# A change to a kernel

A Trainium2 kernel in raw Bass. Each change is traced through the code before it is run; then its result is given, and at the end why.

## The inputs

From the reference program:

~~~python
D_MODEL = 1024
BATCH = 1
SEQ = 512
DEPTH = 1
EPS = 1e-6
N_SUB = 3
D_FF = 2816
CHUNK = 64
HG_HEADS = 4
HG_DK = 128
HG_DV = 128
HG_QK = HG_HEADS * HG_DK
HG_WIDTH = HG_HEADS * HG_DV
GLA_HEADS = 4
GLA_DK = 64
GLA_DV = 128
GLA_K = GLA_HEADS * GLA_DK
GLA_V = GLA_HEADS * GLA_DV
GLA_RANK = 16
GLA_NORMALIZER = 16.0
IN_SPLITS = (HG_QK, HG_QK, HG_WIDTH, HG_WIDTH,
             GLA_K, GLA_K, GLA_V, GLA_V, GLA_RANK,
             D_MODEL, D_MODEL)
IN_WIDTH = sum(IN_SPLITS)
IN_OFFSETS = tuple(int(o) for o in np.cumsum(IN_SPLITS)[:-1])
kernel_name = 'hybrid_hgrn2_gla_macaron_adaln'
_drawn_inputs = setup_inputs
def setup_inputs(seed: int = 0) -> dict:
    key = jax.random.key(seed)
    ks = jax.random.split(key, 20)
    D = D_MODEL
    def w(k, shape, fan_in, s=1.0):
        return jax.random.normal(k, shape, jnp.float32) * (s * fan_in ** -0.5)
    return {
        'x': jax.random.normal(ks[0], (BATCH, SEQ, D), jnp.float32),
        'c': jax.random.normal(ks[1], (BATCH, D), jnp.float32),
        'w_ada': w(ks[2], (DEPTH, D, N_SUB * 3 * D), D, 0.5),
        'b_ada': 0.02 * jax.random.normal(ks[3], (DEPTH, N_SUB * 3 * D), jnp.float32),
        'norm_gains': 1.0 + 0.02 * jax.random.normal(ks[4], (DEPTH, N_SUB, D), jnp.float32),
        'ffn1_w_in': w(ks[5], (DEPTH, D, 2 * D_FF), D),
        'ffn1_w_down': w(ks[6], (DEPTH, D_FF, D), D_FF),
        'w_in_mix': w(ks[7], (DEPTH, D, IN_WIDTH), D),
        'w_gk_up': w(ks[8], (DEPTH, GLA_RANK, GLA_K), GLA_RANK),
        'b_gk_up': 0.1 * jax.random.normal(ks[9], (DEPTH, GLA_K), jnp.float32),
        'lb_logits': 0.5 * jax.random.normal(ks[10], (DEPTH + 1, HG_QK), jnp.float32),
        'hg_norm': 1.0 + 0.02 * jax.random.normal(ks[11], (DEPTH, HG_DV), jnp.float32),
        'gla_norm': 1.0 + 0.02 * jax.random.normal(ks[12], (DEPTH, GLA_DV), jnp.float32),
        'w_up_hg': w(ks[13], (DEPTH, HG_WIDTH, D), HG_WIDTH),
        'w_up_gla': w(ks[14], (DEPTH, GLA_V, D), GLA_V),
        'w_out': w(ks[15], (DEPTH, D, D), D),
        'ffn2_w_in': w(ks[16], (DEPTH, D, 2 * D_FF), D),
        'ffn2_w_down': w(ks[17], (DEPTH, D_FF, D), D_FF),
        'final_norm': 1.0 + 0.02 * jax.random.normal(ks[18], (D,), jnp.float32),
    }
def setup_inputs(seed=0):
    import zlib
    import numpy as np
    out = dict(_drawn_inputs(seed))
    spreads = {}
    factors = {'b_ada': 3.137,
     'norm_gains': 8.0,
     'b_gk_up': 8.0,
     'lb_logits': 8.0,
     'hg_norm': 8.0,
     'gla_norm': 8.0,
     'final_norm': 2.906}
    for name, (base, spread) in spreads.items():
        noise = np.random.default_rng([zlib.crc32(name.encode()), seed]).standard_normal(out[name].shape)
        drawn = base * np.exp(spread * noise) if base else spread * noise
        out[name] = __import__('jax').numpy.asarray(drawn.astype(out[name].dtype))
    for name, factor in factors.items():
        out[name] = (out[name] * factor).astype(out[name].dtype)
    return out
~~~

## The kernel

This version passes the check below. Parts that the changes do not touch are left out, as marked.

~~~python
import concourse.bass as bass
from concourse import mybir
def trunk_program(nc, x, c, w_ada, b_ada, norm_gains, ffn1_w_in, ffn1_w_down, w_in_mix, w_gk_up, b_gk_up,
                  lb_logits, hg_norm, gla_norm, w_up_hg, w_up_gla, w_out, ffn2_w_in, ffn2_w_down,
                  final_norm, out):
    F32, F32R, BF16, I8 = mybir.dt.float32, mybir.dt.float32r, mybir.dt.bfloat16, mybir.dt.int8
    ACT, ALU = mybir.ActivationFunctionType, mybir.AluOpType
    ds = bass.ds
    P = 128
    T = x.shape[1]
    D = x.shape[2]
    DB = D // P
    TT = T // P
    FF = ffn1_w_down.shape[1]
    FB = FF // P
    CW = 256
    NP = FF // CW
    CHUNK = 64
    NC = T // CHUNK
    HEADS = 4
    EPS = 1e-6
    UNIT = DB * CW
    AW = 512
    LN_FLOOR = 2.0 ** -63
    xv = x[0]
    ada = w_ada[0]
    widths = (512, 512, 512, 512, 256, 256, 512, 512, 16, D, D)
    at = [sum(widths[:i]) for i in range(len(widths))]
    HQ, HF, HI, HG, GQ, GK, GV, GG, GLOW, RHG, RGLA = at
    N_F1IN = 0
    N_F1DOWN = N_F1IN + 2 * NP
    N_MIX = N_F1DOWN + 12
    MIX = [("hf", HF, 0), ("hq", HQ, 0), ("vh", HI, 0), ("gh", HG, 0), ("hf", HF, 1), ("hq", HQ, 1),
           ("vh", HI, 1), ("gh", HG, 1), ("low", GLOW, 0), ("gk", GK, 0), ("gq", GQ, 0), ("vg", GV, 0),
           ("gg", GG, 0), ("vg", GV, 1), ("gg", GG, 1)]
    N_END = N_MIX + len(MIX)
    N_OUT = N_END + 12
    N_F2IN = N_OUT + 4
    N_F2DOWN = N_F2IN + 2 * NP
    N_UNITS = N_F2DOWN + 12
# ... lines 41 to 43 left out
    RANK = 16
    from contextlib import ExitStack
    ctx = ExitStack()
    with ctx:
        def sb(name, shape, dt=F32):
            return ctx.enter_context(nc.sbuf_tensor(name, shape, dt))
        def sem(name):
            return ctx.enter_context(nc.semaphore(name))
        X = sb("X", [P, DB, T])
        RAW = [sb(f"RAW{s}", [P, UNIT]) for s in range(2)]
        WH = [sb(f"WH{s}", [P, UNIT], F32R) for s in range(2)]
        WL = [sb(f"WL{s}", [P, UNIT], F32R) for s in range(2)]
        S = sb("S", [P, T])
        PT = sb("PT", [P, 124])
        PST = sb("PST", [124, P])
        MOD = sb("MOD", [P, 9 * DB])
        AV = sb("AV", [P, 4, DB])
        GATE = sb("GATE", [P, 3, DB])
        COND = sb("COND", [P, DB])
        IDENT = sb("IDENT", [P, P])
        ONES = sb("ONES", [P, P])
        MASKF = sb("MASKF", [P, 64])
        MASK = sb("MASK", [P, 6, 64], I8)
        MASKD = sb("MASKD", [P, P], I8)
        RST = sb("RST", [P, T], BF16)
# ... lines 69 to 71 left out
        EPST = sb("EPST", [P, 1])
        LB = sb("LB", [P, HEADS])
        OML = sb("OML", [P, HEADS])
        LBD = sb("LBD", [P, HEADS])
        GT = sb("GT", [P, 2, NC])
        FT = sb("FT", [P, 2, NC])
        GKW = sb("GKW", [RANK, 256])
        H_BYTES = DB * T * 4
        ARENA = 106496
        arena = sb("arena", [P, (ARENA + 2 * H_BYTES) // 4])
        base = arena_offset(nc, arena)
        def place(name, shape, offset, dt=F32):
            return nc.alloc_sbuf_tensor_at(name, shape, dt, offset=base + offset)
        HO = ARENA
        HH = place("HH", [P, DB, T], HO, F32R)
        HL = place("HL", [P, DB, T], HO + H_BYTES, F32R)
        OUTT = place("OUTT", [P, TT, D], HO)
        UH = place("UH", [P, FB, T], 0, F32R)
        UL = place("UL", [P, FB, T], FB * T * 4, F32R)
        NT = 2 * FB * T * 4 - 8192
        TN = place("TN", [P, 2, T], NT)
        HFULL = place("HFULL", [P, 2, T], NT + 4096)
        SG = place("SG", [P, 2, T], 2 * FB * T * 4)
        RMS = place("RMS", [P, T], 2 * FB * T * 4)
        ADAW = [place(f"ADAW{s}", [P, 2, AW], 94208 + 4096 * s) for s in range(2)]
        YF = [place(f"YF{s}", [P, T], 94208 + 2048 * s) for s in range(2)]
        ACC = place("ACC", [P, AW], 102400)
        ADA0 = place("ADA0", [P, 4, DB, AW], 0)
        XST = place("XST", [P, TT, D], 65536)
        ACC0 = place("ACC0", [P, 4, AW], NT)
        QHG = place("QHG", [P, HEADS, T], 0)
        KHG = place("KHG", [P, HEADS, T], 8192)
        CHG = place("CHG", [P, HEADS, T], 16384)
        VHG = place("VHG", [P, TT, 512], 24576)
        QGL = place("QGL", [P, 2, T], 32768)
        KGL = place("KGL", [P, 2, T], 36864)
        CGL = place("CGL", [P, 2, T], 40960)
        VGL = place("VGL", [P, TT, 512], 45056)
        GO = place("GO", [P, 2 * HEADS, T], 53248)
        KP = place("KP", [P, 6, T], 69632)
        SC = place("SC", [P, TT * 640], 81920)
        QP = place("QP", [P, 6, T // 2], 92160)
        QU = place("QU", [P, T], 98304)
        KL = place("KL", [P, T], 100352)
        W256 = place("W256", [P, T], 102400)
        W512 = place("W512", [P, T], 104448)
        YH = [place("YHh", [P, HEADS, T], 8192, F32R), place("YHg", [P, HEADS, T], 0, F32R)]
        YL = [place("YLh", [P, HEADS, T], 16384, F32R), place("YLg", [P, HEADS, T], 24576, F32R)]
        MH = place("MH", [P, DB, T], 53248, F32R)
        ML = place("ML", [P, DB, T], 69632, F32R)
        RG = [place(f"RG{s}", [P, 2, T], 86016 + 4096 * s) for s in range(2)]
        PS = ctx.enter_context(nc.psum_tensor("PS", [P, 8, 512], F32))
        PC_C, PC_BADA, PC_GAIN, PC_FINAL, PC_HGN, PC_GLN, PC_BGK, PC_LB = 0, 8, 80, 104, 112, 113, 114, 116
        raw_in = [sem("raw_in0"), sem("raw_in1")]
        unit_hi = sem("unit_hi")
        unit_lo = sem("unit_lo")
        unit_done = sem("unit_done")
        small_in, x_in, ada0_in, gkw_in = sem("small_in"), sem("x_in"), [sem(f"ada0_in{j}") for j in range(8)], sem("gkw_in")
        ada_in = [sem(f"ada_in{s}") for s in range(2)]
        consts, constd = sem("consts"), sem("constd")
        small_t, small_ready, cond_ready, lb_ready = sem("small_t"), sem("small_ready"), sem("cond_ready"), sem("lb_ready")
        ada_acc, ada_red, mod_ready = sem("ada_acc"), sem("ada_red"), sem("mod_ready")
        xt_done, xready = sem("xt_done"), sem("xready")
        sq_ready, sacc = sem("sq_ready"), sem("sacc")
        ssq_done, v_ready, r_ready, x_ln, x_rms = sem("ssq_done"), sem("v_ready"), sem("r_ready"), sem("x_ln"), sem("x_rms")
        av_ready, t_ready, h_hi, h_lo = sem("av_ready"), sem("t_ready"), sem("h_hi"), sem("h_lo")
# ... lines 138 to 149 left out
        LEVELS = [64, 32, 16, 8, 4, 2]
        def slot(n):
            return n % 2
        def raw_count(n):
            return 16 * (n // 2 + 1)
        def blocks(ap, size):
            return ap.rearrange("p (n b) -> p n b", b=size)
        PREPS = [dict(q=QHG[:, h, :], k=KHG[:, h, :], c=CHG[:, h, :]) for h in range(HEADS)] + \
                [dict(q=QGL[:, g, :], k=KGL[:, g, :], c=CGL[:, g, :]) for g in range(2)]
        PREP_NEEDS = [2, 2, 6, 6, 11, 11]
        V_NEEDS = [3, 3, 7, 7, 12, 12, 14, 14]
        G_NEEDS = [4, 4, 8, 8, 13, 13, 15, 15]
        def prep_of(a):
            return a if a < HEADS else HEADS + (a - HEADS) // 2
        def rows_of(a):
            return slice(0, P) if a < HEADS else slice(64 * (a % 2), 64 * (a % 2) + 64)
        def before_prep(p):
            return {1: 0, 2: 1, 3: 2, 4: 3, 5: 5}[p]
        def norm_in(a):
            if a < HEADS:
                return CHG[:, a, :], KHG[:, a, :]
            return QHG[:, a - HEADS, :], VHG[:, a - HEADS, :]
        STAGES_AT = [(29, 30, 31, 33, 39), (41, 45, 46, 48, 51), (60, 61, 62, 65, 70), (77, 80, 83, 85, 88),
                     (95, 96, 97, 101, 109), (103, 104, 105, 111, 116), (114, 115, 117, 119, 126),
                     (120, 121, 122, 128, 131)]
        GK_AT = 79
        ORDER = ("E0 E1 a0 b0 E2 V0 A0 E3 a1 Q0 b1 T0 E4 U0 V1 A1 Q1 E5 T1 a2 U1 b2 E6 V2 A2 E7 Q2 a3 T2 b3 U2 E8 "
                 "V3 G0 G1 A3 E9 Q3 a4 T3 E10 b4 U3 V4 A4 E11 V5 A5 E12 Q4 a5 T4 b5 U4 Q5 E13 V6 T5 A6 U5 V7 A7 "
                 "E14 Q6 T6 U6 Q7 T7 U7").split()
        def mix_banks(j):
            return (2, 3) if j % 2 == 0 else (0, 1)
# ... lines 181 to 189 left out
        def _(sp):
            def load(n, nslot, dst_cols, src, wait=None):
                if wait is not None:
                    sp.wait_ge(unit_lo, wait)
                sp.dma_start(dst_cols, src).then_inc(raw_in[nslot], 16)
            def cols(w, col, kb0=0, nk=DB, width=CW):
                return w.rearrange("(k p) n -> p k n", p=P)[:, kb0:kb0 + nk, col] if not isinstance(col, int) \
                    else w.rearrange("(k p) n -> p k n", p=P)[:, kb0:kb0 + nk, col:col + width]
            def raw(n, nk=DB, width=CW):
                return RAW[slot(n)][:, 0:nk * width].rearrange("p (k c) -> p k c", c=width)
            for t in range(TT):
# ... lines 201 to 209 left out
            def load_ada(acc, col):
                for j in range(4):
                    sp.wait_ge(ada_acc, acc + 2 * j - 2)
                    sp.dma_start(ADAW[j % 2][:, :, :], ada_rows[:, 2 * j:2 * j + 2, col]).then_inc(ada_in[j % 2], 16)
# ... lines 214 to 217 left out
            def load_down(base_n, i, w, last=False):
                for q in range(2):
                    for piece, (kb0, nk) in enumerate(((0, 8), (8, 8), (16, FB - 16))):
                        n = base_n + 3 * q + piece
                        load(n, slot(n), raw(n, nk), cols(w, ds(2 * CW * i + q * CW, CW), kb0, nk), 6 * i + n - 1)
# ... lines 223 to 261 left out
        def raw_value(n, i_term=0):
            extra = 0
            for q in range(4):
                u = N_END + 3 * q + 2
                if u <= n and slot(u) == slot(n):
                    extra += 1
            return 16 * (n // 2 + 1 + extra) + i_term
# ... lines 269 to 273 left out
            def done(ins):
                cn[0] += 1
                ins.then_inc(consts, 1)
# ... lines 277 to 330 left out
        def _(pe):
            mm = nc.tensor.matmul
            def weights(n, width=CW):
                hi = WH[slot(n)][:, :].rearrange("p (k c) -> p k c", c=width)
                lo = WL[slot(n)][:, :].rearrange("p (k c) -> p k c", c=width)
                return hi, lo
            def three(ps, whi, wlo, ahi, alo, start, stop):
                mm(ps, whi, ahi, start=start, stop=False)
                mm(ps, whi, alo, start=False, stop=False)
                return mm(ps, wlo, ahi, start=False, stop=stop)
            def unit(n, value, banks, ahi, alo, kb0=0, nk=DB, first=True, last=True, wait_h=None,
                     width=CW, before=None):
                pe.wait_ge(unit_lo, value)
                whi, wlo = weights(n, width)
                for k in range(nk):
                    if before is not None:
                        before(k)
                    if wait_h is not None:
                        pe.wait_ge(h_lo, wait_h + k + 1)
                    for m in range(max(width // P, 1)):
                        w = slice(m * P, min((m + 1) * P, width))
                        rows = w.stop - w.start
                        ins = three(PS[0:rows, banks[m], :], whi[:, k, w], wlo[:, k, w], ahi[:, kb0 + k, :],
                                    alo[:, kb0 + k, :], first and k == 0, last and k == nk - 1)
                ins.then_inc(unit_done, 1)
            def unit_v(n, banks, before):
                pe.wait_ge(unit_lo, n + 1)
                whi, wlo = weights(n)
                for t in range(TT):
                    ps = PS[:, banks[t // 2], (t % 2) * CW:(t % 2 + 1) * CW]
                    tok = slice(t * P, (t + 1) * P)
                    for k in range(DB):
                        if k % 4 == 0:
                            before(2 * t + k // 4)
                        mm(ps, HH[:, k, tok], whi[:, k, :], start=k == 0, stop=False)
                        mm(ps, HL[:, k, tok], whi[:, k, :], start=False, stop=False)
                        ins = mm(ps, HH[:, k, tok], wlo[:, k, :], start=False, stop=k == DB - 1)
                ins.then_inc(unit_done, 1)
            def sum_squares(g):
                pe.wait_ge(sacc, 9 * g + 9)
                mm(PS[:, 7, :], ONES[:, :], S[:, :], start=True, stop=True).then_inc(ssq_done, 1)
            pe.wait_ge(consts, 7)
            pe.wait_ge(small_in, 16 * 8)
# ... lines 374 to 382 left out
            for piece in range(4):
                pe.wait_ge(ada_acc, DB * (piece + 1))
                for m in range(4):
                    ins = mm(PS[:, 6, 4 * piece + m:4 * piece + m + 1], ACC0[:, piece, m * P:(m + 1) * P],
                             ONES[:, 0:1], start=True, stop=True)
                ins.then_inc(ada_red, 1)
            def ada_reduce(acc, mod):
                pe.wait_ge(ada_acc, acc)
                pe.wait_ge(mod_ready, mod)
                for m in range(4):
                    ins = mm(PS[:, 6, m:m + 1], ACC[:, m * P:(m + 1) * P], ONES[:, 0:1], start=True, stop=True)
                ins.then_inc(ada_red, 1)
            def ada_reduce_at(at, acc, mod):
                def go(k):
                    if k == at:
                        ada_reduce(acc, mod)
                return go
            def swiglu_in(base_n, which, count, with_ada):
                with pe.Fori(0, count) as i:
                    for half in range(2):
                        n = base_n + half
                        if half == 0:
                            pe.wait_ge(silu_done, 1 + NP * which + i)
                        else:
                            pe.wait_ge(umul_done, 1 + NP * which + i)
                        unit(n, 2 * i + n + 1, (2 * half, 2 * half + 1), HH, HL, wait_h=2 * DB * which if half == 0 else None,
                             before=ada_reduce_at(5, 5 * DB + DB * i, 4 + i) if with_ada and half == 1 else None)
            def down_pair(n0, q, value0, x_value, which, prologue=None):
                banks = (2 * q, 2 * q + 1)
                pe.wait_ge(xready, x_value)
                for piece, (kb0, nk) in enumerate(((0, 8), (8, 8), (16, FB - 16))):
                    if piece == 2:
                        pe.wait_ge(u_lo, 1 + NP * (which + 1))
                        pe.wait_ge(u_hi, NP * (which + 1))
                    unit(n0 + piece, value0 + piece, banks, UH, UL, kb0, nk, first=piece == 0, last=piece == 2)
                    if piece == 0 and prologue is not None:
                        prologue()
            swiglu_in(N_F1IN, 0, NP, True)
# ... lines 421 to 446 left out
            def score_diagonal(a):
                p, r = prep_of(a), rows_of(a)
                q, k = PREPS[p]["q"], PREPS[p]["k"]
                pe.wait_ge(near_done, 6 * a + 4)
                for t in range(TT):
                    tok = slice(t * P, (t + 1) * P)
                    ins = mm(PS[:, 5, tok], k[r, tok], q[r, tok], start=True, stop=True)
                ins.then_inc(score_done, 1)
# ... lines 455 to 471 left out
            def head_out(a):
                pe.wait_ge(mix_evac, V_NEEDS[a])
                pe.wait_ge(evac_v, a + 1)
                pe.wait_ge(evac_a, 2 * a + 2)
                if a:
                    pe.wait_ge(rs_ln, a)
                vv, hv = (VHG, a) if a < HEADS else (VGL, a - HEADS)
                for s in range(TT):
                    ins = mm(PS[:, 7, s * P:T], vv[:, s, hv * P:(hv + 1) * P], SC[:, s * T + s * P:(s + 1) * T],
                             start=s == 0, stop=s == TT - 1)
                ins.then_inc(pv_done, 1)
            def head_norm(a):
                pe.wait_ge(sq_o, a + 1)
                pe.wait_ge(og_done, a + 1)
                mm(PS[:, 7, :], ONES[:, :], norm_in(a)[0], start=True, stop=True).then_inc(n_done, 1)
            def gk_up():
                pe.wait_ge(gkw_in, 16)
                pe.wait_ge(mix_evac, mix_at["low", 0] + 1)
                pe.wait_ge(evac_a, 2 * HEADS - 3)
                pe.wait_ge(rs_ln, HEADS - 1)
                for g in range(2):
                    ins = mm(PS[:, 6 + g, :], GKW[:, g * P:(g + 1) * P], S[0:RANK, :], start=True, stop=True)
                ins.then_inc(gk_mm, 1)
# ... lines 495 to 525 left out
            for pair in range(DB // 2):
# ... lines 527 to 537 left out
                pe.wait_ge(merge, 1 + 3 * pair)
                pe.wait_ge(unit_lo, n + 3)
                whi, wlo = weights(n + 2)
                for br in range(2):
                    for k in range(HEADS):
                        for m in range(2):
                            w = slice(m * P, (m + 1) * P)
                            ins = three(PS[:, 4 + 2 * br + m, :], whi[:, HEADS * br + k, w], wlo[:, HEADS * br + k, w],
                                        YH[br][:, k, :], YL[br][:, k, :], k == 0, k == HEADS - 1)
                ins.then_inc(unit_done, 1)
            def merged(k):
                if k % 2 == 0:
                    pe.wait_ge(m_lo, 2 + k // 2)
                    pe.wait_ge(m_hi, 1 + k // 2)
            pe.wait_ge(sig_done, 9)
            with pe.Fori(0, 2) as i:
                for q in range(2):
                    n = N_OUT + q
                    pe.wait_ge(xready, 16 + 4 * i + 2 * q - 2)
                    unit(n, 2 * i + n + 1, (2 * q, 2 * q + 1), MH, ML, before=merged)
            sum_squares(2)
            swiglu_in(N_F2IN, 1, NP, False)
            pe.wait_ge(u_lo, 2 * NP)
            pe.wait_ge(u_hi, 2 * NP - 1)
            pe.wait_ge(silu_done, 1 + 2 * NP)
            def untranspose(b0):
                def go():
                    for b in (b0, b0 + 1):
                        pe.wait_ge(fin_y, b + 1)
                        if b >= 2:
                            pe.wait_ge(fin_ev, b - 1)
                        for t in range(TT):
                            ins = nc.tensor.transpose(PS[:, 4 + b % 2, t * P:(t + 1) * P],
                                                      YF[b % 2][:, t * P:(t + 1) * P], IDENT[:, :])
                        ins.then_inc(fin_t, 1)
                return go
# ... lines 574 to 584 left out
        def _(act):
            A = nc.scalar.activation
            chain = [0]
            def self_wait(ins):
                chain[0] += 1
                ins.then_inc(act_self, 1)
                act.wait_ge(act_self, chain[0])
# ... lines 592 to 594 left out
            def split_hi(n, raw_val, done_val=None, size=UNIT):
                act.wait_ge(raw_in[slot(n)], raw_val)
                if done_val is not None:
                    act.wait_ge(unit_done, done_val)
                A(WH[slot(n)][:, 0:size], RAW[slot(n)][:, 0:size], ACT.Copy).then_inc(unit_hi, 1)
            def down_size(piece):
                return (UNIT, UNIT, (FB - 16) * CW)[piece]
            def square(b, x_val, sq_free, ap=None):
                act.wait_ge(xready, x_val)
                act.wait_ge(sacc, sq_free)
                A(SG[:, b % 2, :], ap, ACT.Square).then_inc(sq_ready, 1)
            def rms(g):
                act.wait_ge(ssq_done, g + 1)
                A(RMS[:, :], PS[:, 7, :], ACT.Ln, bias=EPST[:, 0:1], scale=1.0 / D).then_inc(x_ln, 1)
                act.wait_ge(x_ln, g + 1)
                A(RMS[:, :], RMS[:, :], ACT.Exp, scale=-0.5).then_inc(x_rms, 1)
            def norm_blocks(g):
                act.wait_ge(av_ready, g + 1)
                for b in range(DB):
                    act.wait_ge(t_ready, DB * g + b + 1)
                    if b >= 2:
                        act.wait_ge(h_lo, DB * g + b - 1)
                    a, sh = AV[:, g, b:b + 1], MOD[:, 3 * DB * g + b:3 * DB * g + b + 1]
                    A(HFULL[:, b % 2, :], TN[:, b % 2, :], ACT.Identity, bias=sh, scale=a)
                    A(HH[:, b, :], TN[:, b % 2, :], ACT.Identity, bias=sh, scale=a).then_inc(h_hi, 1)
            tables = [""]
            def exp_ln_tables():
                if tables[0] != "exp_ln":
                    nc.scalar.preload_act_table_set("natural_log_exp_and_others")
                tables[0] = "exp_ln"
            def silu_tables():
                nc.scalar.preload_act_table_set("silu_and_others")
                tables[0] = "silu"
# ... lines 628 to 642 left out
            def swiglu_in(base_n, which, count, stop_split=False):
                with act.Fori(0, count) as i:
                    n = base_n
                    act.wait_ge(unit_done, 2 * i + n + 1)
                    act.wait_ge(u_lo, 1 + NP * which + i)
                    A(SG[:, :, :], PS[:, 0:2, :], ACT.Silu).then_inc(silu_done, 1)
                    split_hi(n + 2, 16 * i + raw_value(n + 2), 2 * i + n + 1)
                    split_hi(n + 3, 16 * i + raw_value(n + 3), 2 * i + n + 2)
                    act.wait_ge(umul_done, 1 + NP * which + i + 1)
                    A(UH[:, ds(2 * i, 2), :], SG[:, :, :], ACT.Copy).then_inc(u_hi, 1)
            swiglu_in(N_F1IN, 0, NP)
            def down(base_n, i, x0, sacc0, last=False, final=False):
                for q in range(2):
                    for piece in range(3):
                        n = base_n + 3 * q + piece
                        if piece < 2 and not (last and q == 1 and piece == 1):
                            split_hi(n + 2, 16 * 3 * i + raw_value(n + 2), 6 * i + n + 1,
                                     UNIT if q == 1 and piece == 1 else down_size((piece + 2) % 3))
                    for m in range(2):
                        b = 2 * q + m
                        if isinstance(i, int):
                            blk = X[:, 4 * i + b, :]
                        else:
                            blk = X[:, ds(4 * i + b, 1), :].rearrange("p a t -> p (a t)")
                        square(b, x0 + 4 * i + b + 1, sacc0 + 4 * i + b, blk)
                        if final:
                            g = 4 * i + b
                            if g >= 2:
                                act.wait_ge(fin_t, g - 1)
                            A(YF[g % 2][:, :], blk, ACT.Copy, scale=PT[:, PC_FINAL + g:PC_FINAL + g + 1]).then_inc(fin_y, 1)
                            if g >= 2:
                                final_copy(g - 2)
                    if not (last and q == 1):
                        split_hi(n + 2, 16 * 3 * i + raw_value(n + 2), 6 * i + n + 1)
            def final_copy(b):
                act.wait_ge(fin_t, b + 1)
                A(OUTT[:, :, b * P:(b + 1) * P], PS[:, 4 + b % 2, :].rearrange("p (t f) -> p t f", f=P), ACT.Copy)\
                    .then_inc(fin_ev, 1)
# ... lines 681 to 713 left out
            def unit_size(n):
                return DB * RANK if n == N_MIX + mix_at["low", 0] else UNIT
# ... lines 716 to 729 left out
            def near_factors(p):
                exp_ln_tables()
                act.wait_ge(diffs, 12 * p + 6)
                A(QP[:, :, :], QP[:, :, :], ACT.Exp).then_inc(exps, 1)
                for l, B in enumerate(LEVELS):
                    act.wait_ge(diffs, 12 * p + 7 + l)
                    kk = blocks(KP[:, l, :], B)[:, :, 0:B // 2]
                    A(kk, kk, ACT.Exp).then_inc(exps, 1)
            def copy_far(a):
                act.wait_ge(score_done, 6 * a + 5)
                act.wait_ge(evac_v, a + 1)
                diag = SC[:, :].rearrange("p (i x) -> p i x", x=5 * P)
                A(diag[0:64, :, 64:P], PS[0:64, 6, 0:256].rearrange("p (i x) -> p i x", x=64), ACT.Copy)
                A(SC[:, :].rearrange("p (i x) -> p i x", x=2 * T + 2 * P)[:, :, P:2 * P],
                  PS[:, 6, 256:512].rearrange("p (i x) -> p i x", x=P), ACT.Copy).then_inc(evac_a, 1)
                act.wait_ge(score_done, 6 * a + 6)
                A(SC[:, 0:2 * T].rearrange("p (i x) -> p i x", x=T)[:, :, T // 2:T],
                  PS[:, 4, :].rearrange("p (i x) -> p i x", x=T // 2), ACT.Copy).then_inc(evac_a, 1)
            def squares(a):
                act.wait_ge(pv_done, a + 1)
                A(norm_in(a)[0], PS[:, 7, :], ACT.Square).then_inc(sq_o, 1)
            def inverse_rms(a):
                exp_ln_tables()
                act.wait_ge(n_done, a + 1)
                rs = norm_in(a)[1]
                A(rs, PS[:, 7, :], ACT.Ln, bias=EPST[:, 0:1], scale=1.0 / P).then_inc(rs_ln, 1)
                act.wait_ge(rs_ln, a + 1)
                A(rs, rs, ACT.Exp, scale=-0.5).then_inc(rs_ready, 1)
            def output_hi(a):
                act.wait_ge(yf_ready, a + 1)
                A(YH[a // HEADS][:, a % HEADS, :], GO[:, a, :], ACT.Copy).then_inc(y_hi, 1)
            def decay_gla(g):
                exp_ln_tables()
                act.wait_ge(gk_mm, 1)
                if g:
                    act.wait_ge(gk_sub, 2)
                A(S[:, :], PS[:, 6 + g, :], ACT.Abs, bias=PT[:, PC_BGK + g:PC_BGK + g + 1]).then_inc(gk_abs, 1)
                act.wait_ge(gk_abs, g + 1)
                self_wait(A(S[:, :], S[:, :], ACT.Exp, scale=-1.0))
                A(S[:, :], S[:, :], ACT.Ln, bias=ONES[:, 0:1]).then_inc(gk_ln, 1)
# ... lines 770 to 789 left out
            with act.Fori(0, 2) as i:
                for q in range(2):
                    for b in range(2):
                        n = N_END + 3 * q + b
                        act.wait_ge(unit_done, 6 * i + n + 1)
                        act.wait_ge(m_lo, 1 + 2 * i + q)
                        A(RG[b][:, :, :], PS[:, 2 * b:2 * b + 2, :], ACT.Sigmoid).then_inc(sig_done, 1)
                        split_hi(n + 2, 64 * i + raw_value(n + 2), 6 * i + n + 1)
                    n = N_END + 3 * q + 2
                    split_hi(n + 2, 64 * i + raw_value(n + 2), 6 * i + n + 1)
                    act.wait_ge(merge, 1 + 6 * i + 3 * q + 3)
                    A(MH[:, ds(4 * i + 2 * q, 2), :], RG[0][:, :, :], ACT.Copy).then_inc(m_hi, 1)
            tables[0] = "sigmoid"
            exp_ln_tables()
# ... lines 804 to 823 left out
        def _(dve):
            V = nc.vector
            chain = [0]
            def self_wait(ins):
                chain[0] += 1
                ins.then_inc(dve_self, 1)
                dve.wait_ge(dve_self, chain[0])
            def split_lo(n, value, done_val=None, size=UNIT):
                if done_val is not None:
                    dve.wait_ge(unit_done, done_val)
                dve.wait_ge(unit_hi, value)
                s = slot(n)
                V.tensor_tensor(WL[s][:, 0:size], RAW[s][:, 0:size], WH[s][:, 0:size].bitcast(F32), ALU.subtract)\
                    .then_inc(unit_lo, 1)
            def add_square(b, sq_val, acc_val):
                dve.wait_ge(sq_ready, sq_val)
                dve.wait_ge(sacc, acc_val)
                V.tensor_tensor(S[:, :], S[:, :], SG[:, b % 2, :], ALU.add).then_inc(sacc, 1)
            def clear_s():
                V.memset(S[:, :], 0.0).then_inc(sacc, 1)
            def normalise(g, between=None):
                dve.wait_ge(x_rms, g + 1)
                def lo(b):
                    dve.wait_ge(h_hi, DB * g + b + 1)
                    V.tensor_tensor(HL[:, b, :], HFULL[:, b % 2, :], HH[:, b, :].bitcast(F32), ALU.subtract).then_inc(h_lo, 1)
                for b in range(DB):
                    if b >= 2:
                        dve.wait_ge(h_hi, DB * g + b - 1)
                    V.tensor_tensor(TN[:, b % 2, :], X[:, b, :], RMS[:, :], ALU.mult).then_inc(t_ready, 1)
                    if b:
                        lo(b - 1)
                    if b == 4 and between is not None:
                        between()
                lo(DB - 1)
            def scale_vector(g):
                V.scalar_tensor_tensor(AV[:, g, :], MOD[:, 3 * DB * g + DB:3 * DB * g + 2 * DB], 1.0,
                                       PT[:, PC_GAIN + DB * g:PC_GAIN + DB * (g + 1)], ALU.add, ALU.mult).then_inc(av_ready, 1)
            dve.wait_ge(small_t, 1)
            V.tensor_copy(PT[:, :], PS[:, 5, 0:124]).then_inc(small_ready, 1)
            dve.wait_ge(small_ready, 1)
            V.tensor_tensor(LBD[:, :], PT[:, PC_LB:PC_LB + HEADS], PT[:, PC_LB + HEADS:PC_LB + 2 * HEADS],
                            ALU.subtract).then_inc(lb_ready, 1)
            dve.wait_ge(cond_ready, 3)
            V.tensor_scalar(LB[:, :], LB[:, :], LN_FLOOR, None, ALU.max).then_inc(lb_ready, 1)
            def ada_term(k, acc_tile, w, acc_val):
                if k == 0:
                    V.tensor_scalar(acc_tile, w, COND[:, 0:1], None, ALU.mult).then_inc(ada_acc, 1)
                else:
                    dve.wait_ge(ada_acc, acc_val)
                    V.scalar_tensor_tensor(acc_tile, w, COND[:, k:k + 1], acc_tile, ALU.mult, ALU.add).then_inc(ada_acc, 1)
            for piece in range(4):
                for k in range(DB):
                    if k % 4 == 0:
                        dve.wait_ge(ada0_in[2 * piece + k // 4], 16)
                    ada_term(k, ACC0[:, piece, :], ADA0[:, piece, k, :], DB * piece + k)
            dve.wait_ge(ada_red, 4)
            V.tensor_tensor(MOD[:, 0:2 * DB], PS[:, 6, 0:2 * DB], PT[:, PC_BADA:PC_BADA + 2 * DB], ALU.add)\
                .then_inc(mod_ready, 4)
            dve.wait_ge(mod_ready, 4)
            scale_vector(0)
            split_lo(0, 1)
            normalise(0, between=lambda: split_lo(1, 2))
            def ada_piece(red_val, in_val, acc0):
                dve.wait_ge(ada_red, red_val)
                for k in range(DB):
                    j = k // 2
                    if k % 2 == 0:
                        dve.wait_ge(ada_in[j % 2], in_val + 16 * (j // 2 + 1))
                    ada_term(k, ACC[:, :], ADAW[j % 2][:, k % 2, :], acc0 + k)
            def add_ada_bias(i, piece):
                dve.wait_ge(ada_red, i + piece + 1)
                V.tensor_tensor(MOD[:, ds(4 * i + 4 * piece, 4)], PS[:, 6, 0:4], PT[:, ds(4 * i + PC_BADA + 4 * piece, 4)],
                                ALU.add).then_inc(mod_ready, 1)
            ada_piece(4, 0, 4 * DB)
            def swiglu_in(base_n, which, with_ada):
                with dve.Fori(0, NP) as i:
                    n = base_n
                    split_lo(n + 2, 2 * i + n + 3, 2 * i + n + 1)
                    if with_ada:
                        add_ada_bias(i, 4)
                        ada_piece(i + 5, 32 * i + 32, DB * i + 5 * DB)
                    dve.wait_ge(silu_done, 1 + NP * which + i + 1)
                    dve.wait_ge(unit_done, 2 * i + n + 2)
                    V.tensor_tensor(SG[:, :, :], SG[:, :, :], PS[:, 2:4, :], ALU.mult).then_inc(umul_done, 1)
                    split_lo(n + 3, 2 * i + n + 4, 2 * i + n + 2)
                    dve.wait_ge(u_hi, NP * which + i + 1)
                    V.tensor_tensor(UL[:, ds(2 * i, 2), :], SG[:, :, :], UH[:, ds(2 * i, 2), :].bitcast(F32),
                                    ALU.subtract).then_inc(u_lo, 1)
            swiglu_in(N_F1IN, 0, True)
            def add_to_x(i, b, bank, gate, x_val=None):
                if isinstance(i, int):
                    xb, gg = X[:, 4 * i + b, :], GATE[:, gate, 4 * i + b:4 * i + b + 1]
                else:
                    xb = X[:, ds(4 * i + b, 1), :].rearrange("p a t -> p (a t)")
                    gg = GATE[:, gate, ds(4 * i + b, 1)]
                V.scalar_tensor_tensor(xb, PS[:, bank, :], gg, xb, ALU.mult, ALU.add).then_inc(xready, 1)
            def down(base_n, i, gate, sq0, sacc0, last=False, ada=False):
                for q in range(2):
                    for piece in range(3):
                        n = base_n + 3 * q + piece
                        if piece == 2:
                            dve.wait_ge(unit_done, 6 * i + n + 1)
                            for m in range(2):
                                add_to_x(i, 2 * q + m, 2 * q + m, gate)
                            for m in range(2):
                                b = 2 * q + m
                                add_square(b, sq0 + 4 * i + b + 1, sacc0 + 4 * i + b)
                        if not (last and q == 1 and piece >= 1):
                            nxt = (piece + 2) % 3
                            size = (FB - 16) * CW if nxt == 2 and not (q == 1 and piece > 0) else UNIT
                            split_lo(n + 2, 6 * i + n + 3, 6 * i + n + 1, size)
                        if ada and q == 0 and piece == 1:
                            add_ada_bias(i, NP + 4)
                            ada_piece(i + NP + 5, 32 * i + 32 * (NP + 1), DB * i + DB * (NP + 5))
            dve.wait_ge(mod_ready, 6)
            self_wait(V.tensor_scalar(GATE[:, 0, :], MOD[:, 2 * DB:3 * DB], 0.5, None, ALU.mult))
            clear_s()
            with dve.Fori(0, 2) as i:
                down(N_F1DOWN, i, 0, 8, 10, ada=True)
            scale_vector(1)
            normalise(1)
            dve.wait_ge(ada_red, NP + 7)
            V.tensor_tensor(MOD[:, 8 * DB + 4:9 * DB], PS[:, 6, 0:4], PT[:, PC_BADA + 8 * DB + 4:PC_BADA + 9 * DB],
                            ALU.add).then_inc(mod_ready, 1)
            dve.wait_ge(mod_ready, NP + 7)
            V.tensor_copy(GATE[:, 1, :], MOD[:, 5 * DB:6 * DB])
            self_wait(V.tensor_scalar(GATE[:, 2, :], MOD[:, 8 * DB:9 * DB], 0.5, None, ALU.mult))
            def decays(p):
                k, cc = PREPS[p]["k"], PREPS[p]["c"]
                if p < HEADS:
                    dve.wait_ge(mix_evac, PREP_NEEDS[p])
                    V.tensor_scalar(k, k, OML[:, p:p + 1], None, ALU.mult)
                    dve.wait_ge(logf, p + 1)
                V.tensor_tensor_scan(cc, RST[:, :], cc, 0.0, ALU.mult, ALU.add).then_inc(cum, 1)
                dve.wait_ge(cum, p + 1)
                tot = blocks(cc, CHUNK)[:, :, CHUNK - 1:CHUNK]
# ... lines 960 to 968 left out
                V.tensor_copy(GT[:, 1, 2:6:3], t1[:, 3:5])
                self_wait(V.tensor_tensor(GT[:, 1, 1:7:5], t1[:, 2:6:3], t1[:, 3:5], ALU.add))
                V.tensor_tensor(GT[:, 1, 0:8:7], GT[:, 1, 1:7:5], t1[:, 1:7:5], ALU.add).then_inc(gtab, 1)
            def decayed(p):
                q, k = PREPS[p]["q"], PREPS[p]["k"]
# ... lines 974 to 1014 left out
            def gate_out(a):
                dve.wait_ge(sq_o, a + 1)
                dve.wait_ge(mix_evac, G_NEEDS[a])
                V.tensor_tensor(GO[:, a, :], GO[:, a, :], PS[:, 7, :], ALU.mult).then_inc(og_done, 1)
            def finish(a):
                gain = PT[:, PC_HGN:PC_HGN + 1] if a < HEADS else PT[:, PC_GLN:PC_GLN + 1]
                dve.wait_ge(og_done, a + 1)
                dve.wait_ge(rs_ready, a + 1)
                V.scalar_tensor_tensor(GO[:, a, :], GO[:, a, :], gain, norm_in(a)[1], ALU.mult, ALU.mult).then_inc(yf_ready, 1)
            def output_lo(a):
                dve.wait_ge(y_hi, a + 1)
                V.tensor_tensor(YL[a // HEADS][:, a % HEADS, :], GO[:, a, :], YH[a // HEADS][:, a % HEADS, :].bitcast(F32),
                                ALU.subtract).then_inc(y_lo, 1)
            def decay_gla(g):
                cc = CGL[:, g, :]
                dve.wait_ge(gk_abs, g + 1)
                V.tensor_scalar(cc, PS[:, 6 + g, :], PT[:, PC_BGK + g:PC_BGK + g + 1], 0.0, ALU.add, ALU.min).then_inc(gk_sub, 1)
                dve.wait_ge(gk_sub, 2 * g + 1)
                dve.wait_ge(gk_ln, g + 1)
                V.tensor_tensor(cc, cc, S[:, :], ALU.subtract).then_inc(gk_sub, 1)
                dve.wait_ge(gk_sub, 2 * g + 2)
                self_wait(V.tensor_scalar(cc, cc, 1.0 / 16.0, None, ALU.mult))
# ... lines 1037 to 1058 left out
            with dve.Fori(0, 2) as i:
                for q in range(2):
                    for b in range(3):
                        n = N_END + 3 * q + b
                        if b == 2:
                            dve.wait_ge(unit_done, 6 * i + n + 1)
                            dve.wait_ge(sig_done, 1 + 4 * i + 2 * q + 2)
                            for br in range(2):
                                V.tensor_tensor(RG[br][:, :, :], RG[br][:, :, :], PS[:, 4 + 2 * br:6 + 2 * br, :],
                                                ALU.mult).then_inc(merge, 1)
                            dve.wait_ge(merge, 1 + 6 * i + 3 * q + 2)
                            V.tensor_tensor(RG[0][:, :, :], RG[0][:, :, :], RG[1][:, :, :], ALU.add).then_inc(merge, 1)
                        split_lo(n + 2, 6 * i + n + 3, 6 * i + n + 1)
                    dve.wait_ge(m_hi, 2 * i + q + 1)
                    V.tensor_tensor(ML[:, ds(4 * i + 2 * q, 2), :], RG[0][:, :, :],
                                    MH[:, ds(4 * i + 2 * q, 2), :].bitcast(F32), ALU.subtract).then_inc(m_lo, 1)
            clear_s()
            with dve.Fori(0, 2) as i:
                for q in range(2):
                    n = N_OUT + q
                    dve.wait_ge(unit_done, 2 * i + n + 1)
                    for m in range(2):
                        add_to_x(i, 2 * q + m, 2 * q + m, 1)
                    for m in range(2):
                        b = 2 * q + m
                        add_square(b, 16 + 4 * i + b + 1, 19 + 4 * i + b)
                    split_lo(n + 2, 2 * i + n + 3, 2 * i + n + 1)
            scale_vector(2)
            normalise(2)
            swiglu_in(N_F2IN, 1, False)
            clear_s()
            for i in range(2):
                down(N_F2DOWN, i, 2, 24, 28, last=i == 1)
            dve.wait_ge(ssq_done, 4)
            V.tensor_scalar(V4[:, :], PS[:, 7, 0:TT], 1.0 / D, EPS, ALU.mult, ALU.add).then_inc(v_ready, 1)
            dve.wait_ge(r_ready, 1)
            dve.wait_ge(fin_ev, DB)
            for t in (0, 1):
                V.tensor_scalar(OUTT[:, t, :], OUTT[:, t, :], R4[:, t:t + 1], None, ALU.mult).then_inc(fin_v, 1)
def arena_offset(nc, arena):
    size = arena.shape[1] * 4
    return (nc.sbuf_base - size) // 32 * 32
_INS = ["x", "c", "w_ada", "b_ada", "norm_gains", "ffn1_w_in", "ffn1_w_down", "w_in_mix", "w_gk_up", "b_gk_up",
        "lb_logits", "hg_norm", "gla_norm", "w_up_hg", "w_up_gla", "w_out", "ffn2_w_in", "ffn2_w_down", "final_norm"]
def kernel(**inputs):
# ... lines 1104 to 1109 left out
    for name in _INS:
        a = _np.ascontiguousarray(inputs[name])
        arrays[f"in_{name}_dram"] = a
        args.append(nc.dram_tensor(f"in_{name}_dram", a.shape, _mybir.dt.from_np(a.dtype), kind="ExternalInput").ap())
    args.append(nc.dram_tensor("out_0_dram", inputs["x"].shape, _mybir.dt.float32, kind="ExternalOutput").ap())
# ... lines 1115 to 1118 left out
~~~

## The check

Each version is built for the chip and then run in the instruction-level simulator with its race detector on. The run must end, and the outputs must be finite and agree with the reference within bounds. A version can fail by a data race, a semaphore race, a deadlock, NaN or inf, wrong values, a read of memory that it has not written, or a refusal by the build. The simulator fills memory that was never written with NaN and refuses most reads of bytes that still belong to an earlier tile.

## Change 1, to the kernel above

~~~diff
--- before.py
+++ after.py
@@ -98,7 +98,7 @@
         ACC = place("ACC", [P, AW], 102400)
         ADA0 = place("ADA0", [P, 4, DB, AW], 0)
         XST = place("XST", [P, TT, D], 65536)
-        ACC0 = place("ACC0", [P, 4, AW], NT)
+        ACC0 = place("ACC0", [P, 4, AW], HO + 2 * H_BYTES - 4 * AW * 4)
         QHG = place("QHG", [P, HEADS, T], 0)
         KHG = place("KHG", [P, HEADS, T], 8192)
         CHG = place("CHG", [P, HEADS, T], 16384)
@@ -126,6 +126,7 @@
         unit_hi = sem("unit_hi")
         unit_lo = sem("unit_lo")
         unit_done = sem("unit_done")
+        unit_half = sem("unit_half")
         small_in, x_in, ada0_in, gkw_in = sem("small_in"), sem("x_in"), [sem(f"ada0_in{j}") for j in range(8)], sem("gkw_in")
         ada_in = [sem(f"ada_in{s}") for s in range(2)]
         consts, constd = sem("consts"), sem("constd")
@@ -169,10 +170,10 @@
             if a < HEADS:
                 return CHG[:, a, :], KHG[:, a, :]
             return QHG[:, a - HEADS, :], VHG[:, a - HEADS, :]
-        STAGES_AT = [(29, 30, 31, 33, 39), (41, 45, 46, 48, 51), (60, 61, 62, 65, 70), (77, 80, 83, 85, 88),
-                     (95, 96, 97, 101, 109), (103, 104, 105, 111, 116), (114, 115, 117, 119, 126),
-                     (120, 121, 122, 128, 131)]
-        GK_AT = 79
+        STAGES_AT = [(29, 30, 31, 33, 39), (41, 45, 46, 48, 51), (60, 61, 62, 65, 70), (78, 81, 84, 86, 89),
+                     (96, 97, 98, 102, 110), (104, 105, 106, 112, 117), (115, 117, 118, 120, 127),
+                     (121, 122, 123, 129, 132)]
+        GK_AT = 80
         ORDER = ("E0 E1 a0 b0 E2 V0 A0 E3 a1 Q0 b1 T0 E4 U0 V1 A1 Q1 E5 T1 a2 U1 b2 E6 V2 A2 E7 Q2 a3 T2 b3 U2 E8 "
                  "V3 G0 G1 A3 E9 Q3 a4 T3 E10 b4 U3 V4 A4 E11 V5 A5 E12 Q4 a5 T4 b5 U4 Q5 E13 V6 T5 A6 U5 V7 A7 "
                  "E14 Q6 T6 U6 Q7 T7 U7").split()
@@ -353,6 +354,17 @@
                         ins = three(PS[0:rows, banks[m], :], whi[:, k, w], wlo[:, k, w], ahi[:, kb0 + k, :],
                                     alo[:, kb0 + k, :], first and k == 0, last and k == nk - 1)
                 ins.then_inc(unit_done, 1)
+            def unit_x(n, value, banks, ahi, alo, kb0=0, nk=DB, first=True, before=None):
+                pe.wait_ge(unit_lo, value)
+                whi, wlo = weights(n)
+                for m in range(2):
+                    for k in range(nk):
+                        if before is not None and m == 0:
+                            before(k)
+                        w = slice(m * P, (m + 1) * P)
+                        ins = three(PS[:, banks[m], :], whi[:, k, w], wlo[:, k, w], ahi[:, kb0 + k, :],
+                                    alo[:, kb0 + k, :], first and k == 0, k == nk - 1)
+                    ins.then_inc(unit_half if m == 0 else unit_done, 1)
             def unit_v(n, banks, before):
                 pe.wait_ge(unit_lo, n + 1)
                 whi, wlo = weights(n)
@@ -414,7 +426,9 @@
                     if piece == 2:
                         pe.wait_ge(u_lo, 1 + NP * (which + 1))
                         pe.wait_ge(u_hi, NP * (which + 1))
-                    unit(n0 + piece, value0 + piece, banks, UH, UL, kb0, nk, first=piece == 0, last=piece == 2)
+                        unit_x(n0 + piece, value0 + piece, banks, UH, UL, kb0, nk, first=False)
+                    else:
+                        unit(n0 + piece, value0 + piece, banks, UH, UL, kb0, nk, first=piece == 0, last=False)
                     if piece == 0 and prologue is not None:
                         prologue()
             swiglu_in(N_F1IN, 0, NP, True)
@@ -554,7 +568,7 @@
                 for q in range(2):
                     n = N_OUT + q
                     pe.wait_ge(xready, 16 + 4 * i + 2 * q - 2)
-                    unit(n, 2 * i + n + 1, (2 * q, 2 * q + 1), MH, ML, before=merged)
+                    unit_x(n, 2 * i + n + 1, (2 * q, 2 * q + 1), MH, ML, before=merged)
             sum_squares(2)
             swiglu_in(N_F2IN, 1, NP, False)
             pe.wait_ge(u_lo, 2 * NP)
@@ -791,10 +805,9 @@
                 for q in range(2):
                     for b in range(2):
                         n = N_END + 3 * q + b
-                        act.wait_ge(unit_done, 6 * i + n + 1)
+                        split_hi(n + 2, 64 * i + raw_value(n + 2), 6 * i + n + 1)
                         act.wait_ge(m_lo, 1 + 2 * i + q)
                         A(RG[b][:, :, :], PS[:, 2 * b:2 * b + 2, :], ACT.Sigmoid).then_inc(sig_done, 1)
-                        split_hi(n + 2, 64 * i + raw_value(n + 2), 6 * i + n + 1)
                     n = N_END + 3 * q + 2
                     split_hi(n + 2, 64 * i + raw_value(n + 2), 6 * i + n + 1)
                     act.wait_ge(merge, 1 + 6 * i + 3 * q + 3)
@@ -841,7 +854,7 @@
                 V.tensor_tensor(S[:, :], S[:, :], SG[:, b % 2, :], ALU.add).then_inc(sacc, 1)
             def clear_s():
                 V.memset(S[:, :], 0.0).then_inc(sacc, 1)
-            def normalise(g, between=None):
+            def normalise(g, vectors, between=None):
                 dve.wait_ge(x_rms, g + 1)
                 def lo(b):
                     dve.wait_ge(h_hi, DB * g + b + 1)
@@ -850,6 +863,8 @@
                     if b >= 2:
                         dve.wait_ge(h_hi, DB * g + b - 1)
                     V.tensor_tensor(TN[:, b % 2, :], X[:, b, :], RMS[:, :], ALU.mult).then_inc(t_ready, 1)
+                    if b == 1:
+                        vectors()
                     if b:
                         lo(b - 1)
                     if b == 4 and between is not None:
@@ -876,13 +891,14 @@
                     if k % 4 == 0:
                         dve.wait_ge(ada0_in[2 * piece + k // 4], 16)
                     ada_term(k, ACC0[:, piece, :], ADA0[:, piece, k, :], DB * piece + k)
-            dve.wait_ge(ada_red, 4)
-            V.tensor_tensor(MOD[:, 0:2 * DB], PS[:, 6, 0:2 * DB], PT[:, PC_BADA:PC_BADA + 2 * DB], ALU.add)\
-                .then_inc(mod_ready, 4)
-            dve.wait_ge(mod_ready, 4)
-            scale_vector(0)
-            split_lo(0, 1)
-            normalise(0, between=lambda: split_lo(1, 2))
+            def vectors0():
+                dve.wait_ge(ada_red, 4)
+                V.tensor_tensor(MOD[:, 0:2 * DB], PS[:, 6, 0:2 * DB], PT[:, PC_BADA:PC_BADA + 2 * DB], ALU.add)\
+                    .then_inc(mod_ready, 4)
+                dve.wait_ge(mod_ready, 4)
+                scale_vector(0)
+                split_lo(0, 1)
+            normalise(0, vectors0, between=lambda: split_lo(1, 2))
             def ada_piece(red_val, in_val, acc0):
                 dve.wait_ge(ada_red, red_val)
                 for k in range(DB):
@@ -917,16 +933,18 @@
                     xb = X[:, ds(4 * i + b, 1), :].rearrange("p a t -> p (a t)")
                     gg = GATE[:, gate, ds(4 * i + b, 1)]
                 V.scalar_tensor_tensor(xb, PS[:, bank, :], gg, xb, ALU.mult, ALU.add).then_inc(xready, 1)
-            def down(base_n, i, gate, sq0, sacc0, last=False, ada=False):
+            def down(base_n, i, gate, sq0, sacc0, half0, last=False, ada=False):
                 for q in range(2):
                     for piece in range(3):
                         n = base_n + 3 * q + piece
                         if piece == 2:
-                            dve.wait_ge(unit_done, 6 * i + n + 1)
-                            for m in range(2):
-                                add_to_x(i, 2 * q + m, 2 * q + m, gate)
                             for m in range(2):
                                 b = 2 * q + m
+                                if m == 0:
+                                    dve.wait_ge(unit_half, half0 + 2 * i + q + 1)
+                                else:
+                                    dve.wait_ge(unit_done, 6 * i + n + 1)
+                                add_to_x(i, b, b, gate)
                                 add_square(b, sq0 + 4 * i + b + 1, sacc0 + 4 * i + b)
                         if not (last and q == 1 and piece >= 1):
                             nxt = (piece + 2) % 3
@@ -939,9 +957,8 @@
             self_wait(V.tensor_scalar(GATE[:, 0, :], MOD[:, 2 * DB:3 * DB], 0.5, None, ALU.mult))
             clear_s()
             with dve.Fori(0, 2) as i:
-                down(N_F1DOWN, i, 0, 8, 10, ada=True)
-            scale_vector(1)
-            normalise(1)
+                down(N_F1DOWN, i, 0, 8, 10, 0, ada=True)
+            normalise(1, lambda: scale_vector(1))
             dve.wait_ge(ada_red, NP + 7)
             V.tensor_tensor(MOD[:, 8 * DB + 4:9 * DB], PS[:, 6, 0:4], PT[:, PC_BADA + 8 * DB + 4:PC_BADA + 9 * DB],
                             ALU.add).then_inc(mod_ready, 1)
@@ -1076,19 +1093,20 @@
             with dve.Fori(0, 2) as i:
                 for q in range(2):
                     n = N_OUT + q
-                    dve.wait_ge(unit_done, 2 * i + n + 1)
-                    for m in range(2):
-                        add_to_x(i, 2 * q + m, 2 * q + m, 1)
                     for m in range(2):
                         b = 2 * q + m
+                        if m == 0:
+                            dve.wait_ge(unit_half, 4 + 2 * i + q + 1)
+                        else:
+                            dve.wait_ge(unit_done, 2 * i + n + 1)
+                        add_to_x(i, b, b, 1)
                         add_square(b, 16 + 4 * i + b + 1, 19 + 4 * i + b)
                     split_lo(n + 2, 2 * i + n + 3, 2 * i + n + 1)
-            scale_vector(2)
-            normalise(2)
+            normalise(2, lambda: scale_vector(2))
             swiglu_in(N_F2IN, 1, False)
             clear_s()
             for i in range(2):
-                down(N_F2DOWN, i, 2, 24, 28, last=i == 1)
+                down(N_F2DOWN, i, 2, 24, 28, 8, last=i == 1)
             dve.wait_ge(ssq_done, 4)
             V.tensor_scalar(V4[:, :], PS[:, 7, 0:TT], 1.0 / D, EPS, ALU.mult, ALU.add).then_inc(v_ready, 1)
             dve.wait_ge(r_ready, 1)
~~~

### Trace

1. Hunks in order.
   - ACC0 moves from offset NT to `HO + 2 * H_BYTES - 4 * AW * 4`.
   - A semaphore `unit_half` is added.
   - STAGES_AT and GK_AT are renumbered from head 3 on.
   - PE gains `unit_x` (column half outer, k inner), used for down piece 2 and the w_out units.
   - ACT's merge loop does `split_hi(n + 2)` before the Sigmoid.
   - `normalise` takes `vectors`, called after the second TN write; `vectors0` holds the first MOD and AV work.
   - DVE's `down` and w_out loops wait on `unit_half`, then `unit_done`, with each add followed by its square. `half0` is 0, 4, 8.

2. ACC0 bytes. H_BYTES = 8·512·4 = 16384 and HO = 106496, so ACC0 covers 131072 to 139264, exactly the arena's end. HL covers 122880 to 139264, so ACC0 lies under HL blocks 4 to 7. OUTT ends at 122880, ADA0 at 65536 and XST at 81920, so none overlap. HL block 4 is first written by `lo(4)`, after `vectors0` has waited `ada_red` 4, the increment on the fourth piece's last matmul. The Trainium skill's TensorE page says matmuls complete in program order, so every ACC0 read is over.

3. Why it moved: TN is 81920 to 86016, inside the old ACC0. TN blocks 0 and 1 are now written before the `ada_red` wait. With the move, no printed early buffer lies there. Closed.

4. `normalise(0)` order. DVE waits `x_rms` 1, writes TN 0 and 1 (t_ready 2), and then runs `vectors0`: ada_red 4, MOD, mod_ready 4, AV (av_ready 1), split_lo(0). Could this cycle? `rms(0)` needs `ssq_done` 1. The `for piece` loop on PE and the text up to swiglu_in print no `sum_squares(0)`, so it belongs to the omitted lines before the pieces; PE's ada pieces need only DVE's earlier ada_acc. ACT's `norm_blocks(0)` waits av_ready 1, and DVE's first h_hi wait is in `lo(0)`, after `vectors()`. At b=2 DVE waits h_hi 1, already possible. The exact ACT startup order is left out, but nothing printed makes `rms(0)` depend on av_ready.

5. `normalise(1)` and `(2)`: `scale_vector` moves past the `x_rms` wait and two TN writes. TN overlies UL's last four blocks at g=1 and part of ML at g=2. Both are read by PE before `sum_squares(g)`, and `x_rms` follows that, as TN's writes did already. AV is produced before `lo(0)`, so ACT is not starved.

6. `unit_x` accumulation. For w_out, m=0 runs k=0..7 into bank 2q with start at k=0; m=1 does the same in bank 2q+1. For down piece 2, first=False and nk=6, adding to sums that pieces 0 and 1 began; only the last k stops. The two halves use different banks, so one start cannot clear the other's bits. `merged(k)` runs only for m=0, but that pass waits every k before m=1 reads the same MH and ML. The u_lo and u_hi waits remain ahead of the piece 2 call.

7. `unit_half` counts. Each `unit_x` adds one: four in the first down, four in w_out, four in the last down. DVE waits 0+2i+q+1 = 1..4, 4+2i+q+1 = 5..8 and 8+2i+q+1 = 9..12. First trip 1, middle trip 6, last 12: each names one unit. PE alone increments, in order. The omitted PE callers cannot bypass this since the change is inside `down_pair`.

8. PSUM overlap: DVE reads bank 2q in `add_to_x` while PE fills bank 2q+1. The PSUM page of the Trainium skill finds different banks clean. DVE reads 2q+1 only after `unit_done` 6i+n+1. Reuse is gated by xready, whose increments keep their order; for w_out at i=1, q=0 the wait is 18, after both reads of banks 0 and 1.

9. Does add, square, add, square deadlock? DVE's `add_square(0)` needs ACT's `square(0)`, which needs xready for block 0 and earlier splits of pieces 0 and 1. Those need unit_done of pieces 0 and 1 and RAW loads released by unit_lo, already given. PE's m=1 pass waits on nothing, so `unit_done` arrives. In the final down, ACT's `fin_t` wait at g=2 concerns transposes of an earlier pair's blocks, not the second half. If ACT in w_out splits first, it waits on PE and on a RAW load released by unit_lo, already given.

10. Merge loop. `split_hi(n + 2, ..., 6 * i + n + 1)` carries the same unit_done wait that was removed, so the Sigmoid still follows it, and the m_lo wait before RG is kept. RAW for n+2 needs unit n split, which preceded unit n running. WH's old readers, PE and DVE, are finished by unit n. Neither needs the Sigmoid, so no cycle forms.

11. Stage positions, eight per unit. GK at 80 moves from unit 9 into unit 10; unit 10 needs E8, ahead of G0 in ORDER. Head 4's 96 enters unit 12, needing E10 before V4. Head 5's 104 enters unit 13, needing E11 before V5; its 112 enters unit 14, needing E12 before Q5. Head 6's 120 enters the first merge unit, needing E13 before Q6. The last, 132, stays in the second merge unit (128 to 135).

12. One shift is uneven: head 6's second goes 115 to 117 while head 5's fifth goes 116 to 117. Is the pair lost or reordered harmfully? If head_norm(5) goes first, it waits sq_o 6 and og_done 6, from Q5, which precedes V6. So neither order blocks, and head_norm writes bank 7 while printed scores use 4 to 6. How `stages_at` treats two entries at one position is left out; a table keyed by position would drop one and hang.

13. Operands: the new code reuses existing instruction forms with new waits and order, so no illegal operand appears.

14. Weighing: the riskiest new access is DVE reading bank 2q during PE's second half, closed by `unit_half` on m=0's last matmul and separate banks. The early TN write is closed by ACC0's move. The shared position 117 leaves residual doubt about a hang, on unseen lines only. The forecast is that it passes.

Verdict before the run: it passes the check (chance of passing: 84 in 100).

### Result

The version passed the check.

## Why change 1 passed

A near version failed with a data race:

~~~text
RaceCondition: Single-core race (core 0)
WRITE(TN_54) without proper synchronization with prior op READ(ACC0_65) which is PE instruction #35, but this WRITE is only synchronized with PE instructions through #34.
Prior Instruction I-673 :  PE Matmult wait:S[ada_acc]>=8 out=[dt.float32@PS_set+3072:[[4096, 128], [1, 1]]] in=[dt.float32@ONES_set:[[128, 128], [1, 1]], dt.float32@ACC0_65_set:[[2048, 128], [1, 128]]] start_tensor_calc=True stop_tensor_calc=True tile_size=(128, 128) tile_position=(0, 0) 
[cut]
~~~

From that version to this one:

~~~diff
--- before.py
+++ after.py
@@ -99,5 +99,5 @@
         ADA0 = place("ADA0", [P, 4, DB, AW], 0)
         XST = place("XST", [P, TT, D], 65536)
-        ACC0 = place("ACC0", [P, 4, AW], NT)
+        ACC0 = place("ACC0", [P, 4, AW], HO + 2 * H_BYTES - 4 * AW * 4)
         QHG = place("QHG", [P, HEADS, T], 0)
         KHG = place("KHG", [P, HEADS, T], 8192)
~~~

The easiest place to break is startup. `normalise(0, vectors0, ...)` now writes TN blocks 0 and 1 after waiting only for `x_rms`; `dve.wait_ge(ada_red, 4)` sits inside `vectors0`, called after the second write. In the earlier kernel that wait stood before `normalise(0)`, so the PE had finished reading ACC0 before any TN write.

With ACC0 at NT, TN occupies bytes 81920 to 86016 of ACC0's 81920 to 90112, and TN block 0 is ACC0 piece 0. The near version's message names that pair: a TN write against a PE read of ACC0, whose matmul waits `ada_acc>=8` and writes PS offset 3072 (bank 6, column 0), so piece 0, m=0. The write is ordered only through PE instruction #34, the read is #35; the `x_rms` chain likely supplies the #34.

This version puts ACC0 at 131072 to 139264, under HL blocks 4 to 7. HL block 4 is first written by `lo(4)`, after the `ada_red` wait of 4, incremented on each piece's last matmul. The rule, from the message and code: a write over reused bytes must be ordered after every earlier read of them. The new half waits hold too: `unit_half` targets run 1 to 4, 5 to 8, 9 to 12, and the halves use different banks.

The trace in hindsight. The forecast was right. Steps 2 and 3 decided it: they give ACC0's new bytes, the early TN writes and the `ada_red` wait ahead of `lo(4)`. One step is false. Step 5 says "TN overlies UL's last four blocks"; TN is 4096 bytes, so it covers two, blocks 18 and 19 of 0 to 21. The conclusion there is unaffected. Step 4 rests on left-out PE and ACT startup lines, and steps 11 and 12 on left-out `stages_at`. The pass settles, for the simulator, the doubts about a startup cycle and about two stages sharing position 117; a chip run is not run.

To carry over. When work is moved ahead of a semaphore wait, list the buffers it writes and check by bytes whether any shares memory with a buffer whose last reads that wait covered. If one of them is relocated, check the new neighbour's first write as well.
